# A change to a kernel

A Trainium2 kernel in Tile. Each change is traced through the code before it is run; then its result is given, and at the end why.

## The inputs

From the reference program:

~~~python
D_MODEL = 1024
BATCH = 1
SEQ = 256
DEPTH = 2
N_A = DEPTH // 2
N_B = DEPTH - N_A
MEM_LEN = 256
MEM_HEADS = 4
MEM_HEAD_DIM = D_MODEL // 8
MEM_WIDTH = MEM_HEADS * MEM_HEAD_DIM
CONV_DIM = D_MODEL
CONV_WIDTH = 3
FOX_HEADS = 8
FOX_HEAD_DIM = D_MODEL // FOX_HEADS
FOX_WIDTH = FOX_HEADS * FOX_HEAD_DIM
D_FF = ((8 * D_MODEL // 3 + 255) // 256) * 256
Q_BLOCK = 128
RMS_EPS = 1e-6
NEG_INF = float(np.finfo(np.float32).min)
DEPTH_2 = 1
N_DIFF_HEADS = 4
DIFF_HEAD_DIM = 64
DIFF_WIDTH = N_DIFF_HEADS * 2 * DIFF_HEAD_DIM
N_MLA_HEADS = 4
MLA_NOPE_DIM = 128
MLA_ROPE_DIM = 64
MLA_QK_DIM = MLA_NOPE_DIM + MLA_ROPE_DIM
MLA_V_DIM = 128
MLA_Q_RANK = 384
MLA_KV_RANK = 256
MLA_WIDTH = N_MLA_HEADS * MLA_V_DIM
MIX_WIDTH = DIFF_WIDTH + MLA_WIDTH
IN_WIDTH = 3 * DIFF_WIDTH + MLA_Q_RANK + MLA_KV_RANK + MLA_ROPE_DIM
IN_SPLITS = [DIFF_WIDTH, 2 * DIFF_WIDTH, 3 * DIFF_WIDTH,
             3 * DIFF_WIDTH + MLA_Q_RANK, 3 * DIFF_WIDTH + MLA_Q_RANK + MLA_KV_RANK]
def setup_inputs(seed=0):
    out = dict(first_inputs(seed))
    for name, value in second_inputs(seed + 1).items():
        if name != "x":
            out[name + "_2"] = value
    for name, value in third_inputs(seed + 2).items():
        if name != "x":
            out[name + "_3"] = value
    return out
def setup_inputs(seed=0):
    import zlib
    import numpy as np
    out = dict(_drawn_inputs(seed))
    spreads = {}
    factors = {'mem_norm': 7.947,
     'kv_norm': 4.986,
     'g_q_lat_2': 3.062,
     'rel_bias_3': 2.693,
     'norm_mix_w_3': 5.851,
     'norm_ffn_w_3': 12.444,
     'a_log_3': 3.061,
     'dt_bias_3': 8.0,
     'gdn_norm_w_3': 8.0,
     'q_norm_w_3': 8.0,
     'k_norm_w_3': 8.0,
     'router_b_3': 37.893,
     'b1_3': 23.916,
     'b2_3': 64.0}
    for name, (base, spread) in spreads.items():
        noise = np.random.default_rng([zlib.crc32(name.encode()), seed]).standard_normal(out[name].shape)
        drawn = base * np.exp(spread * noise) if base else spread * noise
        out[name] = __import__('jax').numpy.asarray(drawn.astype(out[name].dtype))
    for name, factor in factors.items():
        out[name] = (out[name] * factor).astype(out[name].dtype)
    return out
~~~

## The kernel

This version passes the check below. Parts that the changes do not touch are left out, as marked.

~~~python
import math
from contextlib import ExitStack
from itertools import chain
import numpy as np
import concourse.bacc as bacc
import concourse.bass as bass
import concourse.tile as tile
from concourse import mybir
from concourse.bass_utils import run_bass_kernel_spmd
F32 = mybir.dt.float32
F32R = mybir.dt.float32r
BF16 = mybir.dt.bfloat16
# ... lines 13 to 16 left out
T = 256
D = 1024
NF = 22
EPS = 1e-6
# ... lines 21 to 38 left out
def cat(units):
    u = list(units)
    if len(u) % 2:
        u.append(np.zeros((128, UNIT), np.float32))
# ... lines 43 to 45 left out
def staggered(gu, dn):
    o = []
    for j in range(NF + 1):
        if j < NF:
            o += [gu[j][:, :UNIT], gu[j][:, UNIT:]]
        if j:
            o.append(dn[j - 1])
# ... lines 53 to 66 left out
    o, at = {}, 0
# ... lines 68 to 87 left out
    for qb, at, n in ((0, 0, 128), (1, 128, 256)):
# ... lines 89 to 113 left out
    same = p[:, None] // 64 == p[None, :] // 64
# ... lines 115 to 130 left out
def levels():
    p, j = np.arange(128) % 64, np.arange(64)
    m = []
    for b in (1, 2, 4, 8, 16, 32):
        m.append((p[:, None] // (2 * b) == j[None, :] // (2 * b)) & (p[:, None] // b % 2 == 0)
# ... lines 136 to 153 left out
CONST2 = {n: CONST.pop(n) for n in ("rel", "cos", "sin", "rot")}
# ... lines 155 to 256 left out
class Norm:
    urgent = warm = False
    def __init__(s, net, x, weight=None, eps=D * EPS):
        s.net, s.x, s.weight, s.eps = net, x, weight, eps
    def sums(s, c):
        n = s.net
        if c == 0 and not s.urgent:
            s.sum = n.sp.tile([128, T], F32, name="ssum", tag="ssum", bufs=1)
        q = n.sp.tile([128, T], F32, name="sq", tag="sq", bufs=2) if s.urgent or c else s.sum
        n.nc.scalar.activation(q, s.x[:, c], AF.Square,
                               scale=1.0 if s.weight is None else s.weight[:, c:c + 1])
        if c and not s.urgent:
            n.nc.vector.tensor_add(s.sum, s.sum, q)
        if c == 7 or s.urgent:
            if c == 0 or not s.urgent:
                s.p = n.bank("ssq", (128, 256), "aux", 1)
            n.nc.tensor.matmul(s.p, n.c("ones")[:, :128], q if s.urgent else s.sum,
                               start=c == 0 or not s.urgent, stop=c == 7)
        if c == 7:
            s.rstd = n.cp.tile([128, T], F32, name="rstd", tag="rstd", bufs=2)
            s.exp = n.rsqrt(s.rstd, s.p, s.eps, math.sqrt(D), warm=s.warm)
class Gained(Norm):
    def __init__(s, net, x, gain, shift=None):
        super().__init__(net, x)
        s.gain, s.shift, s.urgent = gain, shift, shift is not None
        s.parts = [t[:, :, :T if shift is None else T + 2] for t in net.xparts()]
        if shift is not None:
            for i in range(2):
                hi, lo = (t[:, :, T + i] for t in s.parts)
                net.nc.vector.tensor_copy(hi, shift)
                net.nc.vector.tensor_sub(lo, shift, hi.bitcast(F32))
    def step(s, c):
        s.net.gain1(*s.parts, s.x, s.gain, c)
        s.sums(c)
class Modulated(Norm):
    urgent = warm = True
    def __init__(s, net, x, gain, mod, n, into):
        super().__init__(net, x)
        s.a, s.shift = net.modcols(gain, mod, n)
        s.xa = into
    def step(s, c):
        s.sums(c)
        s.net.nc.scalar.activation(s.xa[:, c], s.x[:, c], AF.Copy, scale=s.a[:, c:c + 1])
    def finish(s):
        nc, xa = s.net.nc, s.xa
        for c in range(8):
            nc.vector.tensor_mul(xa[:, c], xa[:, c], s.rstd)
            nc.scalar.activation(xa[:, c], xa[:, c], AF.Identity, bias=s.shift[:, c:c + 1])
            if c % 2 == 0:
                s.net.busy(xa[:, c], "acc0", 1)
class Renormed(Gained):
    def __init__(s, net, x, final, gain, mod, n):
        nc = net.nc
        a, shift = net.modcols(gain, mod, n)
        b, t = (net.cp.tile([128, 8], F32, name=f"re{i}", tag=f"re{i}") for i in range(2))
        nc.vector.tensor_mul(b, a, final)
        super().__init__(net, x, b, shift)
        s.weight = net.cp.tile([128, 8], F32, name="rew", tag="rew")
        v = net.cp.tile([128, 8], F32, name="rev", tag="rev")
        nc.vector.tensor_mul(v, final, final)
        nc.vector.tensor_scalar(v, v, EPS, None, op0=ALU.add)
        with net.tc.issue_after(net.primed.ins):
# ... lines 319 to 332 stand in the diff
        s.nc, s.tc, s.I, s.O = nc, tc, I, O
        E = ctx.enter_context
        s.cp = E(tc.tile_pool(name="cp", bufs=1))
        s.wp = E(tc.tile_pool(name="wp", bufs=1))
        s.xp = E(tc.tile_pool(name="xp", bufs=1))
        s.ps = E(tc.tile_pool(name="ps", bufs=1, space=PSUM))
        s.side = iter(())
        s.cut = 2
        s.mods = {}
        s.small = s.cp.tile([128, SMW], F32, name="small")
        nc.scalar.dma_start(s.small, I["small"])
    def pools(s, ctx, eb=2):
        s.EB = eb
        s.sp = ctx.enter_context(s.tc.tile_pool(name="sp", bufs=2))
        s.ap = ctx.enter_context(s.tc.tile_pool(name="ap", bufs=1))
    def sm(s, n):
        return s.small[:, SM[n][0]:SM[n][1]]
    def c(s, n):
        if n in CO:
            return s.const[:, CO[n][0]:CO[n][1]]
        o = CO2 if n in CO2 else CO3
# ... lines 354 to 357 left out
    def bank(s, name="mm", shape=(128, 512), tag="mm", bufs=3):
        return s.ps.tile(list(shape), F32, name=name, tag=tag, bufs=bufs)
# ... lines 360 to 371 left out
        w = s.wp.tile([128, 2 * UNIT], F32, name="raw", tag="raw", bufs=RAWS)
# ... lines 373 to 379 left out
    def parted(s, w):
        hi = s.wp.tile([128, UNIT], F32R, name="whi", tag="whi", bufs=5)
        lo = s.wp.tile([128, UNIT], F32R, name="wlo", tag="wlo", bufs=5)
        for i in range(s.cut):
            c = slice(i * UNIT // s.cut, (i + 1) * UNIT // s.cut)
            s.nc.scalar.activation(hi[:, c], w[:, c], AF.Copy)
            s.nc.vector.tensor_sub(lo[:, c], w[:, c], hi[:, c].bitcast(F32))
        return hi, lo
    def split(s, hi, lo, x):
        a = s.nc.scalar.activation(hi, x, AF.Copy)
        s.nc.vector.tensor_sub(lo, x, hi.bitcast(F32))
        return a
    def mm3(s, out, w, x, first, last):
        mm = s.nc.tensor.matmul
        mm(out, w[0], x[0], start=first, stop=False, skip_group_check=True)
        mm(out, w[0], x[1], start=False, stop=False, skip_group_check=True)
        mm(out, w[1], x[0], start=False, stop=last, skip_group_check=True)
    def xparts(s):
        return [s.xp.tile([128, 8, T + 2], F32R, name=n, tag="xg" + n[1], bufs=1) for n in ("xh", "xl")]
    def gain1(s, hi, lo, x, g, c):
        h = hi[:, c, :T]
        s.nc.scalar.activation(h, x[:, c], AF.Copy, scale=g[:, c:c + 1])
# ... lines 402 to 408 left out
    def rstd(s, x, n, chunks, scale=1.0, lhs=None, name="rstd", tables=False):
# ... lines 410 to 416 left out
        r = (s.cp if name == "rstd" else s.sp).tile([128, T], F32, name=name, tag=name, bufs=2)
        if tables:
            s.tables(LN_EXP, sq)
        exp = s.rsqrt(r, p, n * EPS, math.sqrt(n) * scale)
        if tables:
            s.tables(SILU, exp)
        return r
    def rsqrt(s, r, p, eps, scale, tag="n", warm=False):
        k = (scale / 2) ** (1 / 3)
        nc = s.nc
        t = s.sp.tile(list(r.shape), F32, name="nt", tag=tag + "t", bufs=1)
        y = s.sp.tile(list(r.shape), F32, name="ny", tag=tag + "y", bufs=1)
        busy = s.busy if warm else lambda a: None
        nc.scalar.activation(t, p, AF.Ln, bias=eps)
        busy(t)
        exp = nc.scalar.activation(y, t, AF.Exp, bias=math.log(k), scale=-0.5)
        busy(y)
        nc.vector.scalar_tensor_tensor(t, y, -1.0, y, op0=ALU.mult, op1=ALU.mult)
        busy(t)
        nc.vector.scalar_tensor_tensor(t, p, eps, t, op0=ALU.add, op1=ALU.mult)
        busy(t)
        nc.vector.scalar_tensor_tensor(r, t, 3 * k * k, y, op0=ALU.add, op1=ALU.mult)
        busy(r)
        return exp
    def busy(s, a, *bank):
        s.nc.tensor.matmul(s.bank("warm", (128, T), *bank), s.c("ones")[:, :128], a, start=True, stop=True)
    def tables(s, name, after=None):
# ... lines 444 to 446 left out
        else:
            with s.tc.issue_after(after.ins):
# ... lines 449 to 453 left out
    def ffn(s, nm, w, residual, start=None):
        nc = s.nc
        xg = nm.parts
        acc = s.acc()
        act = {}
        def up(j):
# ... lines 460 to 464 left out
            if j == 0 and start is None:
                s.projs([next(w), next(w)], xg, ps)
            else:
                for i in range(2):
                    s.projs([next(w)], xg, ps[i:i + 1])
            if j == 0:
                if start is not None:
                    start()
                s.early = nm.exp
                s.tables(SILU, nm.exp)
            a = s.sp.tile([128, T], F32, name="fa", tag="A")
            (g, _), (u, _) = ps
            b = s.sp.tile([128, T], F32, name="fb", tag="B")
            nc.vector.tensor_mul(a, g[:, :T], nm.rstd)
            if nm.shift is None:
                nc.scalar.activation(a, a, AF.Silu)
                nc.vector.tensor_mul(b, u, nm.rstd)
                nc.vector.tensor_mul(a, a, b)
            else:
                gc, uc = s.shifted(g), s.shifted(u)
                nc.scalar.activation(a, a, AF.Silu, bias=gc)
                nc.vector.tensor_mul(b, u[:, :T], nm.rstd)
                nc.vector.scalar_tensor_tensor(a, b, uc, a, op0=ALU.add, op1=ALU.mult)
            ah = s.sp.tile([128, T], F32R, name="fh", tag="C")
            al = s.sp.tile([128, T], F32R, name="fl", tag="D")
            last = s.split(ah, al, a)
            if j == NF - 1:
                s.tables(LN_EXP, last)
            act[j] = (ah, al)
        def down(j):
            d = next(w)
            for c in range(8):
                cs = slice(c * 128, c * 128 + 128)
                s.mm3(acc[c // 2][:, c % 2], (d[0][:, cs], d[1][:, cs]), act[j],
                      j == 0 and c % 2 == 0, j == NF - 1)
        for j in range(NF + 1):
# ... lines 501 to 504 left out
            next(s.side, None)
        for c in range(8):
            residual(c, acc[c // 2][:, c % 2])
    def shifted(s, p, scale=1.0):
        c = s.sp.tile([128, 1], F32, name="shc", tag="shc", bufs=4)[:p.shape[0]]
        s.nc.vector.tensor_scalar(c, p[:, T:T + 1], scale, None, op0=ALU.mult)
        return c
    def normed(s, nm, p, out, func=AF.Identity, scale=1.0, rows=slice(0, 128)):
        c = s.shifted(p[rows], scale)
        t = s.sp.tile([128, T], F32, name="nd", tag="nd")[rows]
        s.nc.vector.tensor_mul(t, p[rows, :T], nm.rstd[rows])
        return s.nc.scalar.activation(out, t, func, bias=c, scale=scale)
    def half_step(s, x, xn, then):
        def f(c, p):
            s.nc.vector.scalar_tensor_tensor(xn[:, c], p, 0.5, x[:, c], op0=ALU.mult, op1=ALU.add)
# ... lines 520 to 526 left out
    def gated_step(s, x, gate, xn, then):
        def f(c, p):
            s.nc.vector.scalar_tensor_tensor(xn[:, c], p, gate[:, c:c + 1], x[:, c], op0=ALU.mult,
                                             op1=ALU.add)
            then(c)
        return f
    def projs(s, us, xg, ps):
        for k in range(8):
            ks = slice(k * 128, k * 128 + 128)
            for w, (p, first) in zip(us, ps):
                s.mm3(p, (w[0][:, ks], w[1][:, ks]), (xg[0][:, k], xg[1][:, k]), first and k == 0, k == 7)
    def proj(s, w, xg, p, first=True):
        s.projs([w], xg, [(p, first)])
    def out_proj(s, w, ys, residual):
        acc = s.acc()
        for j, y in enumerate(ys):
            u = next(w)
            for c in range(8):
                cs = slice(c * 128, c * 128 + 128)
                s.mm3(acc[c // 2][:, c % 2], (u[0][:, cs], u[1][:, cs]), y,
# ... lines 547 to 557 left out
    def attend(s, h, logits, vs, out, scale=1.0, causal=True, rows=slice(0, 128), deep=2):
# ... lines 559 to 569 left out
        if scale != 1.0:
            nc.vector.tensor_scalar(m[:, 0:2], m[:, 0:2], scale, None, op0=ALU.mult)
        e = s.sp.tile([128, 2, 256], F32, name="e", tag="e", bufs=s.EB)
        for qb in range(2):
            nc.scalar.activation(e[:, qb, :ns[qb]], lg[:, qb, :ns[qb]], AF.Exp, bias=m[:, qb:qb + 1],
                                 scale=scale, accum_out=m[:, 2 + qb:3 + qb])
# ... lines 576 to 580 left out
    def weigh(s, h, e, vs, out, causal=True, rows=slice(0, 128), deep=2):
# ... lines 582 to 590 left out
        nc.scalar.activation(pT[:, 0], pt[:, 0], AF.Copy)
# ... lines 592 to 597 left out
    def memory_kv(s, mg, mr, mrc, w):
# ... lines 599 to 601 left out
        for h in range(4):
            p = s.bank("mkp", (128, 256))
            s.proj(next(w), mg, p)
            nc.vector.tensor_mul(mk[:, h], p, mr)
        pv = [s.bank(f"mvp{t}") for t in range(2)]
        for g in range(4):
            u = next(w)
# ... lines 609 to 620 left out
    def parts(s, n):
        t = s.ap.tile
        o = []
        for at, m, k in ((0, 8, "mg"), (8, n - 8, "y")):
# ... lines 625 to 628 left out
    def memory_attention(s, w, xg, r, mk, mv, out):
        for h in range(4):
            p = s.bank("qmp", (128, 256))
            s.proj(next(w), xg, p)
# ... lines 633 to 640 left out
    def block1(s, x, following):
        nc, I = s.nc, s.I
        def start():
            for c in range(8):
                nm.sums(c)
# ... lines 646 to 657 left out
        nm = gain("ffn_norm", 0)(x)
        for c in range(8):
            s.gain1(*nm.parts, x, nm.gain, c)
        mem = []
        def memory():
            ms = s.ap.tile([128, 8, T], F32, name="mem", tag="mem", bufs=1)
            for _ in range(WAIT):
# ... lines 665 to 668 left out
            mem.append(s.gained(ms, s.sm("mem_norm")))
            yield
            mr = s.rstd(ms, D, s.chunks(ms), name="mr", tables=True)
# ... lines 672 to 674 left out
        x, nm = ffn(x, nm, 0, gain("mix_norm", 0))
        mkv = [s.memory_kv(*mem, s.stream(f"wm{l}")) for l in range(2)]
        mk, mv = mkv[0]
        xg, r = nm.parts, nm.rstd
        w = s.stream("wain")
        y = s.parts(12)
# ... lines 681 to 685 left out
        cw = s.sm("conv3")
        for c in range(8):
            p = s.bank("up", (128, 256))
            s.proj(next(w), xg, p)
# ... lines 690 to 692 left out
            s.proj(next(w), xg, p)
# ... lines 694 to 696 left out
            v = s.sp.tile([128, T], F32, name="v", tag="C")
            nc.vector.tensor_scalar(v, cu[:, 0:T], cw[:, c:c + 1], None, op0=ALU.mult)
            for j in (1, 2):
                nc.vector.scalar_tensor_tensor(v, cu[:, j:j + T], cw[:, j * 8 + c:j * 8 + c + 1], v,
                                               op0=ALU.mult, op1=ALU.add)
            p = s.bank("bp", (128, 256))
            s.proj(next(w), xg, p)
# ... lines 704 to 707 left out
        nm = gain("ffn_norm", 1)(xn)
        s.out_proj(s.stream("waout"), y, s.full_step(x, xn, nm.step))
        x, nm = ffn(xn, nm, 1, gain("ffn_norm", 2))
# ... lines 711 to 717 left out
        rk = s.sp.tile([128, T], F32, name="rk", tag="r2", bufs=1)
        nc.vector.tensor_copy(rk, nm.rstd)
        x, nm = ffn(x, nm, 2, gain("mix_norm", 1))
        w = s.stream("wkvf")
        p = s.bank("fp", (128, 256))
        s.proj(next(w), kg, p)
        c16 = s.log_sigmoid_cumsum(p, rk)
        kk = s.ap.tile([128, 8, T], F32, name="kk", tag="mem", bufs=1)
        for h in range(8):
            p = s.bank("kp", (128, 256))
            s.proj(next(w), kg, p)
            nc.vector.tensor_mul(kk[:, h], p, rk)
        rkc = s.column(rk, "rkc")
        vv = s.ap.tile([128, 2, 1024], F32, name="vv", tag="vv", bufs=1)
        pv = s.acc()
        for k in range(8):
            u = next(w)
# ... lines 735 to 749 left out
        xg, r = nm.parts, nm.rstd
        w = s.stream("wbq")
        y = s.parts(12)
# ... lines 753 to 755 left out
        nc.vector.tensor_scalar(rq, c16, fs[0:16, 16:17], fs[0:16, 17:18], op0=ALU.mult, op1=ALU.add)
        for h in range(8):
            p = s.bank("qp", (128, 256))
            s.proj(next(w), xg, p)
# ... lines 760 to 762 left out
            nc.vector.tensor_scalar(lq, c16, fs[0:16, h:h + 1], fs[0:16, 8 + h:9 + h],
                                    op0=ALU.mult, op1=ALU.add)
# ... lines 765 to 776 left out
        nm = gain("ffn_norm", 3)(xn)
        s.out_proj(s.stream("wbout"), y, s.full_step(x, xn, nm.step))
        return ffn(xn, nm, 3, following)
    def log1p_exp(s, z, w, tags=("B", "C", "D")):
# ... lines 781 to 785 left out
        nc.vector.tensor_scalar(t, e, 2.0, None, op0=ALU.add)
# ... lines 787 to 790 left out
        for k in (13, 11, 9, 7, 5, 3):
            nc.vector.scalar_tensor_tensor(t, t, 1.0 / k, q, op0=ALU.add, op1=ALU.mult)
        nc.vector.tensor_scalar(t, t, 1.0, 2.0, op0=ALU.add, op1=ALU.mult)
        nc.vector.tensor_mul(t, t, e)
        return t
    def log_sigmoid_cumsum(s, p, r):
# ... lines 797 to 799 left out
        nc.vector.tensor_scalar(z, z, s.sm("bf")[0:16], None, op0=ALU.add)
# ... lines 801 to 803 left out
        nc.vector.tensor_tensor_scan(c, s.c("ones")[0:16], z, 0.0, op0=ALU.mult, op1=ALU.add)
        return c
    def conditions(s):
        nc = s.nc
        for name, c in (("wada", "c_2"), ("wmod", "c_3")):
            ca, t = s.cats[name]
            s.primed = nc.scalar.activation(t, s.sm(c), AF.Exp, scale=-1.0)
            nc.vector.tensor_scalar(t, t, 1.0, None, op0=ALU.add)
            nc.vector.reciprocal(t, t)
            nc.vector.tensor_mul(ca, t, s.sm(c))
    def modulation(s, name, bname):
# ... lines 815 to 817 left out
        for n in range(6):
            a = s.xp.tile([128, 1024], F32, name="macc", tag="macc", bufs=1)
            for k in range(8):
# ... lines 821 to 825 left out
                else:
                    nc.vector.scalar_tensor_tensor(a, w, ca[:, k:k + 1], a, op0=ALU.mult,
                                                   op1=ALU.add)
                if k == 7:
                    for h in range(2):
                        p = s.bank("modp", (128, 4, 128), "aux", 1)
                        for c in range(4):
                            cs = slice((4 * h + c) * 128, (4 * h + c) * 128 + 128)
                            nc.tensor.transpose(p[:, c], a[:, cs], s.c("ident"))
                        ns = slice(n * 8 + 4 * h, n * 8 + 4 * h + 4)
                        nc.vector.tensor_reduce(mod[:, ns], p, axis=AX.X, op=ALU.add)
# ... lines 837 to 843 left out
    def modcols(s, gain, mod, n):
        a = s.cp.tile([128, 8], F32, name="moda", tag="moda", bufs=2)
        s.nc.vector.scalar_tensor_tensor(a, mod[:, n * 8 + 8:n * 8 + 16], 1.0, gain, op0=ALU.add,
                                         op1=ALU.mult)
        return a, mod[:, n * 8:n * 8 + 8]
    def unit(s, w, nm, name):
        p = s.bank(name, (128, T + 2))
        s.proj(next(w), nm.parts, p)
        return p
    def turned(s, w, nm, out, name):
        t = s.sp.tile([128, T], F32, name=name, tag="C")
        s.normed(nm, s.unit(w, nm, name + "p"), t)
# ... lines 856 to 858 left out
        s.nc.scalar.activation(out, p, AF.Copy)
    def latent(s, w, n, nm, gain, name):
        nc = s.nc
        t = s.ap.tile([128, n, T], F32, name=name, tag=name)
        ps = [s.bank("latp", (128, T + 2)) for _ in range(n)]
        s.projs([next(w) for _ in range(n)], nm.parts, [(p, True) for p in ps])
        for c, p in enumerate(ps):
            s.normed(nm, p, t[:, c])
        r = s.rstd(t, n * 128, [t[:, c] for c in range(n)], name="lr")
# ... lines 868 to 873 left out
        return hi, lo
    def rope(s, out, x):
        nc = s.nc
        p = s.bank("rot", (128, 256))
        nc.tensor.matmul(p, s.c("rot"), x, start=True, stop=True)
        t = s.sp.tile([128, T], F32, name="rt", tag="B")
        nc.vector.tensor_mul(t, p, s.c("sin"))
        nc.vector.tensor_mul(out, x, s.c("cos"))
        nc.vector.tensor_add(out, out, t)
    def block2(s, nm, following):
        nc, I = s.nc, s.I
        mm = nc.tensor.matmul
        s.block_const("const2", COW2)
        mod = s.mods["wada"]
        w = s.stream("win2")
        ql = s.latent(w, 3, nm, s.sm("g_q_lat"), "ql")
        kl = s.latent(w, 2, nm, s.sm("g_kv_lat"), "kl")
        kr = s.sp.tile([128, T], F32, name="kr", tag="kr", bufs=1)
        s.normed(nm, s.unit(w, nm, "krp"), kr)
        kpe = s.sp.tile([128, T], F32, name="kpe", tag="kpe", bufs=1)
        s.rope(kpe, kr)
# ... lines 895 to 900 stand in the diff
        nc.vector.tensor_mul(lp[:, 0:1], lm[0:64, 0:1], lm[0:64, 1:2])
        nc.vector.tensor_mul(lp[:, 1:2], lm[0:64, 2:3], lm[0:64, 3:4])
        p = s.bank("lamp", (128, 2), "aux", 1)
        mm(p, s.c("ones")[0:64, 0:128], lp, start=True, stop=True)
        le = s.sp.tile([128, 4], F32, name="le", tag="le", bufs=1)
        nc.scalar.activation(le[:, 0:2], p, AF.Exp)
        nc.vector.tensor_sub(le[:, 2:3], le[:, 0:1], le[:, 1:2])
        lam = le[:, 3:4]
        init = 0.8 - 0.6 * math.exp(-0.3 * 0)
        nc.vector.tensor_scalar(lam, le[:, 2:3], init, None, op0=ALU.add)
        gd = s.sp.tile([128, 1], F32, name="gd", tag="gd", bufs=1)
        nc.vector.tensor_scalar(gd, s.sm("g_diff_out"), 1.0 - init, None, op0=ALU.mult)
        qn = s.ap.tile([128, 4, T], F32, name="qn", tag="qm", bufs=1)
        qp = s.ap.tile([128, 2, T], F32, name="qp", tag="qp", bufs=1)
        kn = s.ap.tile([128, 4, T], F32, name="kn", tag="mk", bufs=2)
        wq = list(s.stream("wqup"))
        for c in range(6):
            p = s.bank("qup", (128, 256))
            u = wq[c // 2]
            for k in range(3):
                cs = slice((c % 2) * 384 + k * 128, (c % 2) * 384 + k * 128 + 128)
                s.mm3(p, (u[0][:, cs], u[1][:, cs]), (ql[0][:, k], ql[1][:, k]), k == 0, k == 2)
            if c < 4:
                nc.scalar.activation(qn[:, c], p, AF.Copy)
            else:
                t = s.sp.tile([128, T], F32, name="qr", tag="D")
                nc.scalar.activation(t, p, AF.Copy)
                s.rope(qp[:, c - 4], t)
        wk = s.stream("wkvup")
        u = next(wk)
        for h in range(4):
            p = s.bank("kup", (128, 256))
            for k in range(2):
                cs = slice(h * 256 + k * 128, h * 256 + k * 128 + 128)
                s.mm3(p, (u[0][:, cs], u[1][:, cs]), (kl[0][:, k], kl[1][:, k]), k == 0, k == 1)
            nc.scalar.activation(kn[:, h], p, AF.Copy)
        u = next(wk)
# ... lines 938 to 947 left out
        y = s.parts(8)
        rel = s.c("rel")
        ns = (128, 256)
        at = (slice(0, 128), slice(128, 384))
        for h in range(4):
            qk = []
            for i in range(2):
                t = s.sp.tile([128, T], F32, name=f"dqk{i}", tag="AB"[i])
                s.normed(nm, s.unit(w, nm, "dqk"), t, scale=64 ** -0.5 if i == 0 else 1.0)
                qk.append(t)
            m = s.sp.tile([128, 16], F32, name="dm", tag="dm")
            es = []
            for i in range(2):
# ... lines 961 to 967 left out
                for qb in range(2):
                    j = 2 * i + qb
                    nc.vector.scalar_tensor_tensor(l[:, at[qb]], rel[:, at[qb]], 2.0 ** (-2.0 * (h + 1)),
                                                   lg[:, qb, :ns[qb]], op0=ALU.mult, op1=ALU.add)
                    nc.vector.tensor_reduce(m[:, j:j + 1], l[:, at[qb]], axis=AX.X, op=ALU.max,
                                            negate=True)
                    nc.scalar.activation(e[:, qb, :ns[qb]], l[:, at[qb]], AF.Exp, bias=m[:, j:j + 1],
                                         accum_out=m[:, 4 + j:5 + j])
                es.append(e)
# ... lines 977 to 984 left out
            def out(p, h=h):
                o = s.sp.tile([128, T], F32, name="do", tag="C")
                nc.vector.tensor_copy(o, p)
                r = s.rstd(o, 128, [o], name="dr")
# ... lines 989 to 1003 left out
        xn = s.new_x()
        nm = Gained(s, xn, *s.modcols(s.sm("g_ffn"), mod, 3))
        s.out_proj(s.stream("wout2"), y[:8], s.gated_step(x, mod[:, 16:24], xn, nm.step))
        x = xn
        ffn_norm, xn = nm, s.new_x()
        nm = []
        def step(c):
            if c == 0:
                nm.append(following(xn))
            nm[0].step(c)
        s.ffn(ffn_norm, s.stream("wf2"), s.gated_step(x, mod[:, 40:48], xn, step))
        return xn, nm[0]
    def deltanet(s, w, nm, between):
        nc = s.nc
        mm = nc.tensor.matmul
        ident, ones = s.c("ident"), s.c("ones")
        tile = lambda n, shape, tag=None: s.ap.tile([128] + list(shape), F32, name=n, tag=tag or n)
        half = (slice(0, 64), slice(64, 128))
        TH = [(t, h) for t in range(2) for h in range(4)]
        f8 = lambda a: a.rearrange("p a b -> p (a b)")
# ... lines 1024 to 1031 stand in the diff
        for t in range(2):
            nc.tensor.transpose(p[:, t], sr[:, t * 128:(t + 1) * 128], ident[0:16, 0:16])
        st = s.sp.tile([128, 2, 16], F32, name="st", tag="st", bufs=1)
        nc.vector.tensor_copy(st, p)
        s.st = st
        sm = s.sp.tile([128, 14, 8], F32, name="gsm", tag="gsm", bufs=1)
        v = lambda i: sm[:, i].rearrange("p (a b) -> p a b", a=2)
        beta, g, gc, gl, eg, dk, z, ea, rk, br, ebr, qs = (v(i) for i in range(12))
        nc.scalar.activation(beta, st[:, :, 0:4], AF.Exp, scale=-1.0)
        nc.vector.tensor_scalar(beta, beta, 1.0, None, op0=ALU.add)
        nc.vector.reciprocal(beta, beta)
        nc.vector.tensor_add(z, st[:, :, 4:8], s.sm("dt_bias")[:, None, :].to_broadcast([128, 2, 4]))
        l = s.log1p_exp(f8(z), ("ls0", "ls1", "ls2"))
        nc.vector.scalar_tensor_tensor(f8(g), f8(z), 0.0, l, op0=ALU.max, op1=ALU.add)
        nc.scalar.activation(ea[:, 0], s.sm("a_log"), AF.Exp)
        for t in range(2):
            nc.vector.scalar_tensor_tensor(g[:, t], g[:, t], -1.0, ea[:, 0], op0=ALU.mult, op1=ALU.mult)
        p = s.bank("gcp", (128, 4, 8), "aux", 1)
        same = s.c("same")
        for j, m in enumerate((s.c("tri"), same, same[:, 0:1].to_broadcast([128, 128]),
                               same[:, 64:65].to_broadcast([128, 128]))):
            mm(p[:, j], m, f8(g), start=True, stop=True)
        nc.vector.tensor_copy(f8(gc), p[:, 0])
        nc.vector.tensor_sub(f8(gl), p[:, 1], f8(gc))
        egl = s.sp.tile([128, 2, 8], F32, name="egl", tag="egl", bufs=1)
        nc.scalar.activation(egl, p[:, 2:4], AF.Exp)
        nc.scalar.activation(dk, gl, AF.Exp)
        nc.scalar.activation(eg, gc, AF.Exp)
        p = bank("dtp", "acc0")
        for t, h, i in blocks:
            r = half[i]
            mm(p[r, t, h], g[r, t, h:h + 1].to_broadcast([64, 64]), s.c("tri64")[r], start=True, stop=True)
        DT = tile("DT", (2, 4, 64))
        a8 = lambda a: a.rearrange("p a b c -> p (a b) c")
        nc.vector.tensor_sub(a8(DT), a8(p), f8(gc)[:, :, None].to_broadcast([128, 8, 64]))
        nc.vector.tensor_add(a8(DT), a8(DT), s.c("decm")[:, None, :].to_broadcast([128, 8, 64]))
# ... lines 1068 to 1081 stand in the diff
            p = s.bank(name, (128, 2, 4), "aux", 1)
            for h in range(4):
                q = s.sp.tile([128, T], F32, name="sq", tag="sq", bufs=2)
                nc.scalar.activation(q, x[:, h], AF.Square)
                for n in range(4):
                    t, i = divmod(n, 2)
                    mm(p[half[i], t, h:h + 1], q[:, n * 64:n * 64 + 64], ones[:, 0:1], start=True,
                       stop=True)
            return p
        ka, qa, kd = tile("ka", (4, T)), tile("qa", (4, T)), tile("kd", (2, 4, 128))
# ... lines 1092 to 1099 stand in the diff
        nc.vector.tensor_mul(dk, dk, rk)
        bp = bank("brp", "acc1")
        for t, h, i in blocks:
            r = half[i]
            mm(bp[r, t, h], br[r, t, h:h + 1].to_broadcast([64, 64]), ident[r, r], start=True, stop=True)
        p = bank("klp", "acc2")
        for t, h, i in blocks:
            ks = ka[:, h, t * 128 + i * 64:t * 128 + i * 64 + 64]
            mm(p[half[i], t, h], ks, ks, start=True, stop=True)
        nc.vector.tensor_mul(a8(DT), a8(DT), f8(rk)[:, :, None].to_broadcast([128, 8, 64]))
        LT, S, TT, Y = (tile(n, (2, 4, 64)) for n in ("LT", "S", "TT", "Y"))
        nc.vector.tensor_mul(LT, DT, bp)
        nc.vector.tensor_mul(LT, LT, p)
        lev = lambda b: s.lev[:, None, b * 64:(b + 1) * 64].to_broadcast([128, 8, 64])
        nc.vector.scalar_tensor_tensor(a8(S), a8(LT), -1.0, lev(0), op0=ALU.mult, op1=ALU.mult)
        nc.vector.tensor_add(a8(S), a8(S), s.c("id64")[:, None, :].to_broadcast([128, 8, 64]))
        BB, SB, YB = (s.ap.tile([128, 2, 4, 128], F32, name=n, tag=t)
                      for n, t in (("BB", "vb"), ("SB", "u"), ("YB", "o")))
        for x in (BB, SB, YB):
            for i in range(2):
                nc.gpsimd.memset(x[half[i], :, :, half[1 - i]], 0.0)
        def diagonal(x, y):
            for i in range(2):
                nc.scalar.activation(x[half[i], :, half[i]], y[half[i]], AF.Copy)
# ... lines 1124 to 1128 left out
        for t in range(2):
            diagonal(SB[:, t], S[:, t])
            nc.scalar.activation(TT[:, t], quad("s1p", f"acc{t}", SB[:, t], lambda h: s.c("id64")),
                                 AF.Copy)
        for b in range(1, 5):
# ... lines 1134 to 1137 left out
            for t in range(2):
                p = quad("yp", f"acc{t}", BB[:, t], lambda h: TT[:, t, h])
                nc.scalar.activation(Y[:, t], p, AF.Copy)
                diagonal(YB[:, t], p)
                p = quad("dtp", f"acc{t}", SB[:, t], lambda h: Y[:, t, h])
                nc.vector.tensor_sub(TT[:, t], TT[:, t], p)
                p = quad("dsp", f"acc{2 + t}", YB[:, t], lambda h: S[:, t, h])
                nc.vector.tensor_sub(S[:, t], S[:, t], p)
                if b < 4:
                    diagonal(SB[:, t], S[:, t])
        fst, snd = ([slice(64 * i + o, 64 * i + o + 32) for i in range(2)] for o in (0, 32))
        a, b = slice(0, 32), slice(32, 64)
        p = s.bank("yp", (128, 2, 4, 32), "acc0", 1)
        for t, h, i in blocks:
            mm(p[snd[i], t, h], LT[fst[i], t, h, b], TT[fst[i], t, h, a], start=True, stop=True)
        nc.scalar.activation(Y[snd[0], :, :, a], p[snd[0]], AF.Copy)
        nc.vector.tensor_copy(Y[snd[1], :, :, a], p[snd[1]])
        p = s.bank("dsp", (128, 2, 4, 32), "acc2", 1)
        for t, h, i in blocks:
            mm(p[fst[i], t, h], Y[snd[i], t, h, a], S[snd[i], t, h, b], start=True, stop=True)
        nc.scalar.activation(S[fst[0], :, :, b], p[fst[0]], AF.Copy, scale=-1.0)
        nc.vector.tensor_scalar(S[fst[1], :, :, b], p[fst[1]], -1.0, None, op0=ALU.mult)
        for t in range(2):
            p = s.bank("ktp", (128, 4, 128), "aux", 1)
            for h in range(4):
# ... lines 1163 to 1169 stand in the diff
        nc.vector.tensor_copy(qs, p)
        AT = tile("AT", (2, 4, 64))
        p = bank("kqp", "aux")
        for t, h, i in blocks:
            c = slice(t * 128 + i * 64, t * 128 + i * 64 + 64)
            mm(p[half[i], t, h], ka[:, h, c], qa[:, h, c], start=True, stop=True)
        nc.vector.tensor_mul(AT, DT, p)
        zs = s.xp.tile([128, 4, T], F32, name="zs", tag="macc", bufs=1)
        for h in range(4):
            p = s.unit(w, nm, "zp")
            with s.tc.issue_after(last.ins):
                sl = s.normed(nm, p, zs[:, h], AF.Silu)
        R, u, o = (tile(n, (2, 4, 128)) for n in ("R", "u", "o"))
        for h in range(4):
            va = s.sp.tile([128, T], F32, name="va", tag="A")
            sl = conv(va, 8 + h)
            p = s.bank("vtp", (128, 2, 128), "aux", 1)
            for t in range(2):
                nc.tensor.transpose(p[:, t], va[:, t * 128:(t + 1) * 128], ident)
            for t in range(2):
                nc.scalar.activation(R[:, t, h], p[:, t], AF.Copy, scale=beta[:, t, h:h + 1])
        s.tables(LN_EXP, sl)
        state = None
        for n in range(4):
            t, i = divmod(n, 2)
            r = half[i]
            cs = slice(n * 64, n * 64 + 64)
            if state is not None:
                p = s.bank("xp", (128, 4, 128), "acc0", 1)
                for h in range(4):
                    mm(p[r, h], ka[:, h, cs], state[:, h], start=True, stop=True)
                e = s.sp.tile([128, 4, 128], F32, name="kst", tag="kst", bufs=1)
                for h in range(4):
                    nc.scalar.activation(e[r, h], p[r, h], AF.Copy, scale=ebr[r, t, h:h + 1])
# ... lines 1204 to 1207 left out
            nc.scalar.activation(u[r, t], p[r], AF.Copy)
            if n < 3:
# ... lines 1210 to 1216 left out
                else:
                    for h in range(4):
                        nc.vector.scalar_tensor_tensor(new[:, h], state[:, h],
                                                       egl[:, i, t * 4 + h:t * 4 + h + 1], p[:, h],
                                                       op0=ALU.mult, op1=ALU.add)
            if state is not None:
                p = s.bank("o1p", (128, 4, 128), "acc3", 1)
                for h in range(4):
                    mm(p[r, h], qa[:, h, cs], state[:, h], start=True, stop=True)
                for h in range(4):
                    nc.scalar.activation(o[r, t, h], p[r, h], AF.Copy, scale=eg[r, t, h:h + 1])
# ... lines 1228 to 1230 left out
            if state is None:
                nc.scalar.activation(o[r, t], p[r], AF.Copy)
# ... lines 1233 to 1239 left out
        nc.vector.scalar_tensor_tensor(so, qs, EPS * 128 * 128, so, op0=ALU.mult, op1=ALU.add)
        f = v(13)
        s.rsqrt(f, so, EPS * EPS * 128 * 128, math.sqrt(128), "s")
        for t, h in TH:
            nc.scalar.activation(o[:, t, h], o[:, t, h], AF.Copy, scale=f[:, t, h:h + 1])
# ... lines 1245 to 1247 left out
        for h in range(4):
# ... lines 1249 to 1255 left out
            y.append((hi[:, h], lo[:, h]))
        return y
    def sparse_attention(s, w, nm):
        nc = s.nc
        mm = nc.tensor.matmul
# ... lines 1261 to 1268 left out
        def qk(cs):
            for c in cs:
                s.normed(nm, s.unit(w, nm, "qkp"), x[:, c])
        qk(range(4))
        ki = s.sp.tile([128, T], F32, name="ki", tag="ki", bufs=1)
        s.normed(nm, s.unit(w, nm, "kip"), ki)
# ... lines 1275 to 1277 left out
        for c in range(4):
            qi = s.sp.tile([128, T], F32, name="qi", tag="D")
            s.normed(nm, s.unit(w, nm, "qip"), qi)
            for a in range(2):
# ... lines 1282 to 1288 left out
                for qb in range(2):
# ... lines 1290 to 1294 left out
                    else:
                        nc.vector.scalar_tensor_tensor(score[:, qb, :n], r[:, qb, :n], wi[:, qb, h:h + 1],
                                                       score[:, qb, :n], op0=ALU.mult, op1=ALU.add)
# ... lines 1298 to 1312 left out
        s.rsqrt(rn, p, 64 * EPS, 8.0)
# ... lines 1314 to 1335 left out
                for qb in range(2):
                    n = ns[qb]
                    o = 128 * (1 - qb)
                    mm(p[:, qb, :n], x[hs, h // 2, qb * 128:qb * 128 + 128], x[hs, 4 + h // 2, :n],
                       start=True, stop=False)
                    mm(p[:, qb, :n], s.c("flip"), hk[:, o:o + n], start=False, stop=True)
                for qb in range(2):
                    n = ns[qb]
                    nc.vector.tensor_add(p[:, qb, :n], p[:, qb, :n], score[:, qb, :n])
            def out(p, h=h):
                hs = slice((h % 2) * 64, (h % 2) * 64 + 64)
                s.split(hi[hs, h // 2], lo[hs, h // 2], p)
            s.attend(h, logits, lambda kc, h=h: v[:, kc, h * 64:(h + 1) * 64], out,
                     rows=slice((h % 2) * 64, (h % 2) * 64 + 64), deep=4)
        return [(hi[:, c], lo[:, c]) for c in range(4)]
    def mixer3(s, nm):
        nc, I = s.nc, s.I
        s.block_const("const3", COW3)
        s.lev = s.ap.tile([128, 384], BF16, name="lev", tag="lev")
        nc.scalar.dma_start(s.lev, I["levels"])
        s.onehot = s.ap.tile([32, 512], F32, name="onehot")
# ... lines 1357 to 1365 stand in the diff
        xn, h = s.new_x(), s.xp.tile([128, 8, T], F32, name="h", tag="xgl", bufs=1)
        nm = Modulated(s, xn, s.sm("norm_ffn"), mod, 3, h)
        s.rb = s.cp.tile([128, 32], F32, name="rb")
        p = s.bank("rbp", (128, 32))
        for k in range(8):
            nc.tensor.matmul(p, nm.shift[:, k:k + 1].to_broadcast([128, 128]), rw[:, k], start=k == 0,
                             stop=k == 7)
        nc.vector.tensor_add(s.rb, p, s.sm("router_b"))
        nm.lg = None
        def step(c):
            nm.step(c)
            if c == 0:
                nm.lg = s.bank("lgt", (32, 256))
            nc.tensor.matmul(nm.lg, rw[:, c], h[:, c], start=c == 0, stop=c == 7)
        s.out_proj(s.stream("wout3"), ya + yb, s.gated_step(x, mod[:, 16:24], xn, step))
        return xn, nm
    def moe(s, x, nm, ctx):
        nc, I = s.nc, s.I
        mm = nc.tensor.matmul
        mod = s.mods["wmod"]
        mp = ctx.enter_context(s.tc.tile_pool(name="mp", bufs=1))
        s.sp = mp
# ... lines 1388 to 1390 left out
        iota, before, eye = cm[:, 0:128], cm[:, 128:256], cm[0:64, 256:288]
        lt = mp.tile([32, 256], F32, name="lt")
        nc.vector.tensor_mul(lt, nm.lg, nm.rstd[0:32])
# ... lines 1394 to 1407 left out
        nc.vector.tensor_reduce(sc[:, 0:2], gt, axis=AX.X, op=ALU.add)
        for t in range(2):
            nc.vector.tensor_tensor_scan(pre[:, t], s.c("ones")[:, :32], eq[:, t], sc[:, t:t + 1],
                                         op0=ALU.mult, op1=ALU.add)
# ... lines 1412 to 1417 left out
        nc.vector.scalar_tensor_tensor(pos, pp, 1.0, sel, op0=ALU.add, op1=ALU.mult)
        nc.vector.tensor_scalar(pos, pos, -1.0, None, op0=ALU.add)
# ... lines 1420 to 1423 left out
        for t in range(2):
            for i in range(2):
# ... lines 1426 to 1428 left out
                cs = slice(i * 512, i * 512 + 512)
                s.split(hh[:, t, cs], hl[:, t, cs], p.rearrange("p a b -> p (a b)"))
        for t in range(2):
            nc.vector.tensor_scalar(sc[:, 2 + t:3 + t], m8[:, t, 0:1], -1.0, None, op0=ALU.mult)
            nc.scalar.activation(ex[:, t], l[:, t], AF.Exp, bias=sc[:, 2 + t:3 + t])
# ... lines 1434 to 1442 left out
        def gather(g):
# ... lines 1444 to 1448 left out
            xg = [mp.tile([128, 8, 2, 128], F32R, name="gx", tag="gx", bufs=3) for _ in range(2)]
            for k in range(8):
# ... lines 1451 to 1454 left out
                for a in range(2):
                    nc.scalar.activation(xg[a][:, k], p[:, :, a * 128:(a + 1) * 128], AF.Copy)
                yield
            Gf = G.bitcast(F32)
            for a in range(2):
# ... lines 1460 to 1464 left out
                nc.scalar.activation(q, p, AF.Copy)
# ... lines 1466 to 1470 left out
                nc.vector.tensor_reduce(q, p, axis=AX.X, op=ALU.add)
# ... lines 1472 to 1475 left out
        def up(e, side):
            p = [s.ps.tile([128, 512], F32, name=f"p1{i}", tag=f"acc{i}") for i in range(4)]
            x = X[e]
            for k in range(8):
                for i, u in enumerate(s.units(I["wmoe1"][e * 8 + k])):
# ... lines 1481 to 1484 left out
                    next(side, None)
# ... lines 1486 to 1489 left out
        def activate(e, p):
            b = mp.tile([128, 1024], F32, name="ml", tag="ml", bufs=1)
            for n in range(2):
# ... lines 1493 to 1495 left out
                nc.scalar.activation(a, a, AF.Silu, scale=ALPHA)
                nc.vector.tensor_scalar(b[:, ns], p[2 + n], 7.0, -7.0, op0=ALU.min, op1=ALU.max)
                nc.vector.scalar_tensor_tensor(b[:, ns], b[:, ns], 1.0, a, op0=ALU.add, op1=ALU.mult)
            A[e] = b
        def turn(e):
            b = A.pop(e)
# ... lines 1502 to 1504 left out
            for n in range(2):
# ... lines 1506 to 1510 left out
                nc.scalar.activation(th[:, h4], p, AF.Copy, scale=1.0 / ALPHA)
# ... lines 1512 to 1514 left out
        def down(e, between):
            th, tlo = A.pop(e)
            p = [s.bank(f"p2{i}") for i in range(2)]
            for k in range(8):
                if k == MID:
                    between()
                if k % 2 == 0:
                    us = s.units(I["wmoe2"][e * 4 + k // 2])
                u = next(us)
# ... lines 1524 to 1529 left out
            gs = GS.pop(e)
            for n in range(2):
                ns = slice(n * 512, n * 512 + 512)
                nc.scalar.activation(yh[:, ns], p[n], AF.Copy, scale=gs)
# ... lines 1534 to 1537 left out
        def combine(g):
            if g == 15:
                for c in range(8):
                    nc.vector.scalar_tensor_tensor(acc[:, c], acc[:, c], g2(c), x[:, c], op0=ALU.mult,
                                                   op1=ALU.add)
            for c2 in range(4):
                p = s.bank("cbp", (128, 2, 256), *(("aux", 1) if g < 15 else (f"acc{c2}", 1)))
                for c in range(2):
                    cs = slice((2 * c2 + c) * 128, (2 * c2 + c) * 128 + 128)
                    for i, (a, q) in enumerate((a, q) for a in range(2) for q in range(2)):
                        mm(p[:, c], Y[2 * g + a][q][:, cs], GT[2 * g + a], start=i == 0, stop=i == 3)
# ... lines 1549 to 1552 left out
                for c in range(2):
                    nc.vector.scalar_tensor_tensor(o[:, c], p[:, c], g2(2 * c2 + c), o[:, c], op0=ALU.mult,
                                                   op1=ALU.add)
                nc.sync.dma_start(s.O["out"][:, 2 * c2:2 * c2 + 2], o)
        for _ in gather(0):
# ... lines 1558 to 1561 left out
        s.tables(SILU, nc.scalar.activation(b1, r, AF.Copy))
# ... lines 1563 to 1573 left out
        for c2 in range(4):
            p = s.bank("b2p", (128, 2, 256), "aux", 1)
            for c in range(2):
                cs = slice((2 * c2 + c) * 128, (2 * c2 + c) * 128 + 128)
                mm(p[:, c], b2[:, cs], gT, start=True, stop=True)
            nc.scalar.activation(acc[:, 2 * c2:2 * c2 + 2], p, AF.Copy)
        n = s.most(mp, sel)
        for e in range(33):
            side = []
            if e:
                side.append(turn(e - 1))
            if e % 2 and e < 31:
                side.append(gather(e // 2 + 1))
# ... lines 1587 to 1591 left out
            for _ in side:
# ... lines 1593 to 1610 left out
    def overflow(s, mp, n, acc, pos, gate, hh, hl, iota, g2):
        nc, I = s.nc, s.I
        mm = nc.tensor.matmul
# ... lines 1614 to 1620 left out
        with s.tc.If(n > 128):
            with s.tc.For_i(0, 32) as e:
# ... lines 1623 to 1625 left out
                for t in range(2):
                    nc.vector.tensor_scalar(c4[:, t:t + 1], c4[:, t:t + 1], -128.0, None, op0=ALU.add)
# ... lines 1628 to 1664 left out
                for i in range(2):
# ... lines 1666 to 1669 left out
                    nc.scalar.activation(c, a, AF.Sigmoid, scale=ALPHA)
                    nc.vector.tensor_scalar(b[:, ns], p[2 + i], 7.0, -7.0, op0=ALU.min, op1=ALU.max)
                    nc.vector.scalar_tensor_tensor(b[:, ns], b[:, ns], 1.0, a, op0=ALU.add, op1=ALU.mult)
# ... lines 1673 to 1682 left out
                for c in range(8):
                    q = s.bank("yo", (128, 256), "aux", 1)
                    mm(q, y[:, c * 128:(c + 1) * 128], GT, start=True, stop=True)
                    nc.vector.scalar_tensor_tensor(acc[:, c], q, g2(c), acc[:, c], op0=ALU.mult,
                                                   op1=ALU.add)
            nc.sync.dma_start(s.O["out"], acc)
def build(nc, tc, I, O):
    with ExitStack() as ctx:
# ... lines 1691 to 1693 left out
        cold = n.cp.tile([128, T], F32, name="cold", tag="rstd", bufs=2)
        nc.vector.memset(cold, 0.0)
        for _ in range(8):
            nc.tensor.matmul(n.bank("warm", (128, T)), cold[:, 0:128], cold, start=True, stop=True)
        n.head = n.wp.tile([128, 2 * UNIT], F32, name="raw", tag="raw", bufs=RAWS)
# ... lines 1699 to 1723 left out
    I = {k: nc.dram_tensor(k, v.shape, mybir.dt.from_np(v.dtype), kind="ExternalInput").ap()
         for k, v in L.items()}
# ... lines 1726 to 1732 left out
~~~

## The check

Each version is built for the chip and then run in the instruction-level simulator with its race detector on. The run must end, and the outputs must be finite and agree with the reference within bounds. A version can fail by a data race, a semaphore race, a deadlock, NaN or inf, wrong values, a read of memory that it has not written, or a refusal by the build. The simulator fills memory that was never written with NaN and refuses most reads of bytes that still belong to an earlier tile. Tile gives a tile its slot at its first write; tiles of one tag take their slots in the order in which the code first writes them, while other ready work may be reordered; a deadlock over slots is found when the kernel is built.

## Change 1, to the kernel above

~~~diff
--- before.py
+++ after.py
@@ -319,14 +319,16 @@
             net.rsqrt(t, v, 0.0, 1.0, "s")
         nc.vector.tensor_mul(s.weight, t, v)
         s.final, s.eps = final, D * EPS * EPS
+    def statistics(s):
+        s.yn = Norm(s.net, s.x)
+        for c in range(8):
+            s.yn.sums(c)
+        return s.yn.exp
     def renormed(s):
-        n = Norm(s.net, s.x)
-        for c in range(8):
-            n.sums(c)
         y = s.net.new_x()
         for c in range(8):
             s.net.nc.vector.scalar_tensor_tensor(y[:, c], s.x[:, c], s.final[:, c:c + 1],
-                                                 n.rstd, op0=ALU.mult, op1=ALU.mult)
+                                                 s.yn.rstd, op0=ALU.mult, op1=ALU.mult)
         return y
 class Net:
     def __init__(s, nc, tc, ctx, I, O):
@@ -895,6 +897,7 @@
         dv = s.ap.tile([128, 2, 512], F32, name="dv", tag="mv", bufs=2)
         for h in range(4):
             s.turned(w, nm, dv[:, :, h * 128:h * 128 + 128], "dv")
+        nm.statistics()
         x = nm.renormed()
         lp = s.sp.tile([64, 2], F32, name="lp", tag="lp", bufs=1)
         lm = s.sm("lam")
@@ -1024,8 +1027,9 @@
         blocks = [(t, h, i) for t, h in TH for i in range(2)]
         def bank(name, tag, w=64):
             return s.bank(name, (128, 2, 4, w), tag, 1)
-        p, *early = (s.bank(n, (128, T + 2)) for n in ("sp", "cvp", "cvp"))
-        s.projs([next(w) for _ in range(3)], nm.parts, [(a, True) for a in (p, *early)])
+        p = s.unit(w, nm, "sp")
+        early = [s.bank("cvp", (128, T + 2)) for _ in range(2)]
+        s.projs([next(w) for _ in range(2)], nm.parts, [(a, True) for a in early])
         sr = s.sp.tile([16, T], F32, name="sr", tag="sr", bufs=1)
         s.normed(nm, p, sr, rows=slice(0, 16))
         p = s.bank("spt", (128, 2, 16), "aux", 1)
@@ -1068,14 +1072,25 @@
         last = nc.scalar.activation(DT, DT, AF.Exp)
         s.tables(SILU, last)
         cw = s.sm("conv4")
+        cs = s.sp.tile([128, 48], F32, name="cs", tag="cs", bufs=1)
+        late = s.sp.tile([128, 12, 3], F32, name="late", tag="late", bufs=1)
+        nc.vector.tensor_copy(cs[:, 0:12], cw[:, 0:12])
+        for k in range(12, 48, 12):
+            nc.vector.tensor_add(cs[:, k:k + 12], cs[:, k - 12:k], cw[:, k:k + 12])
+        for i in range(3):
+            nc.vector.tensor_copy(late[:, :, i], cs[:, 24 - 12 * i:36 - 12 * i])
         def conv(out, c):
-            p = s.sp.tile([128, T], F32, name="cv", tag="C")
-            s.normed(nm, early.pop(0) if early else s.unit(w, nm, "cvp"), p)
-            nc.scalar.activation(out, p, AF.Copy, scale=cw[:, 36 + c:37 + c])
+            p = early.pop(0) if early else s.unit(w, nm, "cvp")
+            b, sh = s.shifted(p, cs[:, 36 + c:37 + c]), s.shifted(p, -1.0)
+            t = s.sp.tile([128, T], F32, name="cv", tag="C")
+            nc.vector.tensor_mul(t, p[:, :T], nm.rstd)
+            nc.scalar.activation(out, t, AF.Identity, scale=cw[:, 36 + c:37 + c], bias=b)
             for d in (1, 2, 3):
                 k = (3 - d) * 12 + c
-                nc.vector.scalar_tensor_tensor(out[:, d:], p[:, :T - d], cw[:, k:k + 1], out[:, d:],
+                nc.vector.scalar_tensor_tensor(out[:, d:], t[:, :T - d], cw[:, k:k + 1], out[:, d:],
                                                op0=ALU.mult, op1=ALU.add)
+            nc.vector.scalar_tensor_tensor(out[:, 0:3], late[:, c], sh, out[:, 0:3], op0=ALU.mult,
+                                           op1=ALU.add)
             with s.tc.issue_after(last.ins):
                 return nc.scalar.activation(out, out, AF.Silu)
         def sums(x, name):
@@ -1092,8 +1107,11 @@
         for h in range(4):
             sl = conv(ka[:, h], 4 + h)
         s.tables(LN_EXP, sl)
+        with s.tc.issue_after(sl.ins):
+            exp = between()
         p = sums(ka, "k2")
-        last = s.rsqrt(rk, p, EPS, 1.0, "s")
+        with s.tc.issue_after(exp.ins):
+            last = s.rsqrt(rk, p, EPS, 1.0, "s")
         s.tables(SILU, last)
         nc.vector.tensor_mul(br, beta, rk)
         nc.vector.tensor_mul(ebr, eg, br)
@@ -1163,7 +1181,6 @@
                 nc.tensor.transpose(p[:, h], ka[:, h, t * 128:(t + 1) * 128], ident)
             for h in range(4):
                 nc.scalar.activation(kd[:, t, h], p[:, h], AF.Copy, scale=dk[:, t, h:h + 1])
-        between()
         for h in range(4):
             conv(qa[:, h], h)
         p = sums(qa, "q2")
@@ -1357,9 +1374,8 @@
         nc.scalar.dma_start(s.onehot, I["onehot"])
         mod = s.mods["wmod"]
         w = s.stream("win3")
-        xs = []
-        ya = s.deltanet(w, nm, lambda: xs.append(nm.renormed()))
-        x, = xs
+        ya = s.deltanet(w, nm, nm.statistics)
+        x = nm.renormed()
         yb = s.sparse_attention(w, nm)
         rw = s.ap.tile([128, 8, 32], F32, name="rw")
         nc.scalar.dma_start(rw, I["router"])
~~~

### Trace

1. The diff, in order.
 - `Renormed.statistics` now builds `s.yn = Norm(...)`, runs its eight `sums` and returns `s.yn.exp`. `renormed` keeps only `new_x` and eight products with `s.yn.rstd`. Tags touched by `statistics`: `ssum`, `sq`, `nt`, `ny`, `rstd`, PSUM `aux`.
 - block2 calls `nm.statistics()` directly before `nm.renormed()`.
 - deltanet: `sp` is projected alone through `unit`, and two `cvp` banks are then projected together (tag `mm`, 3 slots).
 - New `cs` [128,48] and `late` [128,12,3] in `sp`. `conv` works on the unshifted product and adds the shift through `b` and `sh` (tag `shc`, 4 slots).
 - `between()` moves from after the `kd` copies to before `sums(ka, "k2")`, with ACT ordering edges.
 - mixer3 passes `nm.statistics` and runs `renormed` after deltanet.

2. Attribute lifetime. Is `s.yn` set before `renormed` reads it? In block2 the call stands one line above. In mixer3, deltanet calls `between()` once, unconditionally, and `renormed` follows. `sums(7)` sets `s.rstd` and `s.exp = n.rsqrt(...)`, and `rsqrt` returns the Exp instruction, so `exp.ins` exists. The block2 caller ignores the value. Closed.

3. Tag `rstd` in `cp`, 2 slots, now held over most of deltanet. Sequence of first writes: the block2 ffn norm, the Renormed `nm` for mixer3, `yn`, then the Modulated norm. With `nm.rstd` in slot 0, `yn` takes slot 1 once the ffn norm's readers finish; those readers all precede deltanet. The Modulated norm needs slot 0, freed by the last `normed` of `sparse_attention`, which is earlier in the code than `out_proj`. Would another `rstd` allocation fall inside deltanet? The printed calls there are `rsqrt` into existing tiles. Some tail lines are left out, but the printed ones show no tile of this tag. No waiting cycle appears.

4. Tag of `new_x`. `y` is still created before `xn`; only the moment moves. `s.x` must remain intact until `renormed`: deltanet's `xp` tile is `zs`, tag `macc`, and `xn` is created only after `renormed`. So `nm.x` is still live, and its release after the eight products is earlier in code than any later claimant.

5. PSUM `aux`, 1 slot, around the moved call. `between()` takes `ssq` at c == 7, matmul with start and stop both true since `urgent` is False. `rsqrt` reads it in Ln and in `scalar_tensor_tensor(t, p, eps, t, ...)`. `k2` then takes `aux` after those reads. Could the edge to `exp` close a loop? `last = s.rsqrt(rk, ...)` has its ACT work behind `exp`; `exp` depends on Ln, on the `ssq` matmul and on the squares, which sit behind `sl`. `sl` sits behind the DT Exp. No edge points forward. Temporaries: `yn` uses `nt`/`ny`, `rk` uses the "s" tags, so neither waits on the other. `sq` has 2 slots, each freed by its add or matmul. `ssum` has one slot, freed by the matmul. No deadlock follows.

6. Activation tables. `s.tables(LN_EXP, sl)` precedes `between()`, and SILU is requested only after the Exp of `rk`. With `issue_after(exp.ins)` the Exp of `yn` comes before `last`, so it also precedes the SILU switch. The Trainium skill's ScalarE page says a function absent from the active set gives garbage, and that a back-end pass normally puts a load before each activation needing one. The body of `tables` is partly left out. As printed, the new order places both Ln and Exp pairs inside the LN_EXP span, whereas `between()` formerly ran after the SILU request.

7. Projections. `unit` does `proj(next(w), nm.parts, p)` on a (128, T+2) bank, consuming unit 0; the two others take units 1 and 2, the same assignment as before. Banks: `sp` plus two `cvp` fill the three `mm` slots; `sp` is freed by `normed`. First two `conv` calls pop `early`; the third allocates an `mm` slot after the first's reads. The `mm3` groups of `sp` and the two `cvp` each have their own bank, so `has_written` clearing cannot touch another group. Closed.

8. Algebra of `conv`. Old: q = t + s for each column, out[j] = sum over d ≤ j of w(3-d)·q[j-d]. New main part: w3·t[j] plus b, where b = s·cs[36+c].
 - Prefix loop: k = 12, 24, 36, with `cs[k] = cs[k-12] + cw[k]`, so `cs[36+c]` = w0+w1+w2+w3.
 - j = 0: taps d = 1, 2, 3 are missing, so the excess is s(w2+w1+w0) = s·cs[24+c]. `late[:, :, 0]` = cs[24:36]. Match.
 - j = 1: d = 2, 3 missing, s(w0+w1) = s·cs[12+c]; `late[:, :, 1]` = cs[12:24]. Match.
 - j = 2: d = 3 missing, s·w0; `late[:, :, 2]` = cs[0:12]. Match.
 - j ≥ 3: all taps present, no correction.
 `sh` = -s and the last op does late·sh + out, so the sign is right. For c = 11, the ends are 36+11 = 47 and cs[35], both inside 48.

9. Operands. `shifted(p, cs[:, 36+c:37+c])` puts an AP where a float stood: `tensor_scalar` with a [P,1] pointer scalar is an ordinary VectorE form. Only one tensor input, from PSUM. `nc.vector.tensor_mul(t, p[:, :T], nm.rstd)` has one PSUM input, one SBUF. `late[:, c]` is [128,3], matching `out[:, 0:3]`. Identity takes pointer scale and bias, computing t·w3 + b, as in `normed`. All SBUF operands start at partition 0, so no quadrant mismatch.

10. Name capture. `cs` is a closure variable; `cs = slice(n * 64, ...)` later rebinds it in deltanet. Does any `conv` run after? Calls are the `ka` loop, the `qa` loop and `conv(va, 8 + h)`, all before the state loop. Between, printed code uses `c`, `ks`, `a`, `b`; `b` and `t` inside `conv` are local. Lines left out near `BB` show nothing printed that rebinds `cs`. Closed on the printed lines.

11. Slots of `shc` and `C`. Each `conv` takes two of four `shc`; the fifth waits for `b` of two calls earlier, read by the Identity, which needs nothing newer. `t`, tag `C` with 2 slots, is last read by the d = 3 op. `cs` and `late` are written before any `conv` and have one generation each. Growth is about 192 + 160 bytes padded, under 0.5 KiB; the total cannot be formed.

12. Weighing. No printed line gives a cycle, unwritten read or changed value. The riskiest new access is the `late` correction over `out[:, 0:3]`; the prefix order `24 - 12 * i` closes it. The remaining doubts are the unseen space total and unseen rebinding of names. A pass is forecast.

Verdict before the run: it passes the check (chance of passing: 86 in 100).

### Result

The version passed the check.

## Why change 1 passed

A near version deadlocked:

~~~text
DeadlockException: Deadlock detected!
Tile ssq_18192 (needed by I-18193, InstMatmult from kernel.py::273) is waiting for a slot of tag 'aux' of pool 'ps' (bufs=1); all of that tag's slots are held by k2_18144.
Tile cvp_18940 (needed by I-18949, InstMatmult from kernel.py::396) is waiting for a slot of tag 'mm' of pool 'ps' (bufs=3); all of that tag's slots are held by cvp_18891, zp_18813, zp_18849.
Tile nd_18846 (needed by I-18847, InstTensorTensor from kernel.py::517) is waiting for a slot of tag 'nd' (without tag= or offset=, a tile's tag is its name) of pool 'sp' (bufs=2); all of that tag's slots are held by nd_18772, nd_18810.
[cut]
~~~

From that version to this one:

~~~diff
--- before.py
+++ after.py
@@ -1108,7 +1108,7 @@
             sl = conv(ka[:, h], 4 + h)
         s.tables(LN_EXP, sl)
-        p = sums(ka, "k2")
         with s.tc.issue_after(sl.ins):
             exp = between()
+        p = sums(ka, "k2")
         with s.tc.issue_after(exp.ins):
             last = s.rsqrt(rk, p, EPS, 1.0, "s")
~~~

The tight place is tag `aux`, which has one slot. `sums(ka, "k2")` takes it through `s.bank(name, (128, 2, 4), "aux", 1)` and keeps it until `last = s.rsqrt(rk, p, EPS, 1.0, "s")` has read `p`. That `rsqrt` stands inside `with s.tc.issue_after(exp.ins)`, so its ScalarE work waits for the Exp that `between()` returns. That Exp needs `s.p = n.bank("ssq", (128, 256), "aux", 1)`.

In the passing order, `exp = between()` stands before `p = sums(ka, "k2")`. `ssq` is written and read first, then `k2` takes the slot, and the edge to `exp` points backward.

The near version writes `k2` first. Its message says `ssq_18192` waits for the `aux` slot held by `k2_18144`. `k2` is released only by a `rsqrt` ordered behind `exp`, and `exp` needs `ssq`: a cycle. The waits of `cvp_18940` and `nd_18846` are likely backlog, since `zp` units end in a Silu issued after `last`. The rule comes from the code and the message: with one slot, tiles of a tag follow code order, so an added edge must not make the holder's reader wait for a later claimant.

The trace in hindsight. Step 5 decided it: it traced `ssq`, then `k2`, through `aux` and found no edge pointing forward. Step 12 nevertheless named the `late` correction as riskiest; the near run points to `aux`.

Step 7, "the third allocates an `mm` slot after the first's reads": false. `sp` and the two `cvp` fill three slots, and the slot of `sp`, freed by `normed` into `sr`, serves the third `conv` call.

Step 9, Identity with "pointer scale and bias ... as in `normed`": false. The printed `normed` calls give a float scale, 1.0 or `64 ** -0.5`; only the bias is a pointer.

Step 3, "The Modulated norm needs slot 0, freed by the last `normed` of `sparse_attention`": false. The last reader of `yn.rstd` is the eighth product of `renormed`, which now stands before `sparse_attention`, so the slot of `yn` is free earlier and can serve the Modulated norm.

Steps 6, 10 and 11 left open the body of `tables`, the names rebound in unseen lines and the space total. The pass settles the names and the space for the build and the simulator; whether the simulator checks the active table set is not shown, and no chip run is shown.

To carry over. When a call that allocates from a one-slot PSUM tag is moved and an `issue_after` edge is added to it, check that the slot's current holder can be released without the instruction that still needs that slot.
